# A change to a kernel

A Trainium2 kernel in raw Bass. Each change is traced through the code before it is run; then its result is given, and at the end why.

## The inputs

From the reference program:

~~~python
D_MODEL = 1024
BATCH = 1
SEQ = 512
DEPTH = 1
CHUNK = 64
N_HEADS = D_MODEL // 128
HEAD_DIM = 64
ATT_W = N_HEADS * HEAD_DIM
Q_BLOCK = 128
CONV_C = D_MODEL // 2
CONV_K = 31
PEER_HEADS = 8
PEER_DK = 128
PEER_DHALF = PEER_DK // 2
N_KEYS = 128
N_EXPERTS = N_KEYS * N_KEYS
PEER_TOPK = 16
PEER_BLOCK = 128
ALPHA = (2.0 * DEPTH) ** 0.25
BETA = (8.0 * DEPTH) ** -0.25
LN_EPS = 1e-5
SPLIT_SIZES = (ATT_W, ATT_W, ATT_W, N_HEADS, CONV_C, CONV_C, D_MODEL, D_MODEL)
IN_WIDTH = int(sum(SPLIT_SIZES))
kernel_name = "hybrid_fox_conformer_peer_block"
_drawn_inputs = setup_inputs
def setup_inputs(seed: int = 0) -> dict:
    key = jax.random.key(seed)
    ks = jax.random.split(key, 24)
    f32 = jnp.float32
    nrm = lambda k, shp: jax.random.normal(k, shp, f32)
    L, D = DEPTH, D_MODEL
    return {
        "x": nrm(ks[0], (BATCH, SEQ, D)),
        "c": nrm(ks[1], (BATCH, D)),
        "w_mod": nrm(ks[2], (L, D, 6 * D)) * (0.5 * D ** -0.5),
        "b_mod": nrm(ks[3], (L, 6 * D)) * 0.02,
        "w_in": nrm(ks[4], (L, D, IN_WIDTH)) * D ** -0.5,
        "b_f": jax.random.uniform(ks[5], (L, N_HEADS), f32, 1.0, 5.0),
        "conv_w": nrm(ks[6], (L, CONV_K, CONV_C)) * CONV_K ** -0.5,
        "conv_b": nrm(ks[7], (L, CONV_C)) * 0.02,
        "conv_ln_g": 1.0 + 0.02 * nrm(ks[8], (L, CONV_C)),
        "conv_ln_b": 0.02 * nrm(ks[9], (L, CONV_C)),
        "w_attn_out": nrm(ks[10], (L, ATT_W, D)) * (ATT_W ** -0.5 * BETA),
        "w_conv_out": nrm(ks[11], (L, CONV_C, D)) * (CONV_C ** -0.5 * BETA),
        "w_out": nrm(ks[12], (L, D, D)) * (D ** -0.5 * BETA),
        "ln1_g": 1.0 + 0.02 * nrm(ks[13], (L, D)),
        "ln1_b": 0.02 * nrm(ks[14], (L, D)),
        "peer_wq": nrm(ks[15], (L, D, PEER_HEADS * PEER_DK)) * D ** -0.5,
        "peer_sub_keys": nrm(ks[16], (L, 2, N_KEYS, PEER_DHALF)) * PEER_DHALF ** -0.5,
        "peer_u": nrm(ks[17], (L, N_EXPERTS, D)) * D ** -0.5,
        "peer_v": nrm(ks[18], (L, N_EXPERTS, D)) * BETA,
        "ln2_g": 1.0 + 0.02 * nrm(ks[19], (L, D)),
        "ln2_b": 0.02 * nrm(ks[20], (L, D)),
    }
def setup_inputs(seed=0):
    import zlib
    import numpy as np
    out = dict(_drawn_inputs(seed))
    spreads = {}
    factors = {'conv_b': 3.061, 'conv_ln_g': 3.967, 'conv_ln_b': 4.261, 'ln2_g': 2.835, 'ln2_b': 2.949}
    for name, (base, spread) in spreads.items():
        noise = np.random.default_rng([zlib.crc32(name.encode()), seed]).standard_normal(out[name].shape)
        drawn = base * np.exp(spread * noise) if base else spread * noise
        out[name] = __import__('jax').numpy.asarray(drawn.astype(out[name].dtype))
    for name, factor in factors.items():
        out[name] = (out[name] * factor).astype(out[name].dtype)
    return out
~~~

## The kernel

This version passes the check below. Parts that the changes do not touch are left out, as marked.

~~~python
from contextlib import ExitStack
import concourse.bass as bass
from concourse import mybir
F32 = mybir.dt.float32
F32R = mybir.dt.float32r
I32 = mybir.dt.int32
U32 = mybir.dt.uint32
ALU = mybir.AluOpType
ACT = mybir.ActivationFunctionType
AX = mybir.AxisListType.X
P = 128
D = 1024
T = 512
KD = D // P
TT = T // P
HEADS = 8
DH = 64
AW = HEADS * DH
AT = AW // P
CC = 512
CT = CC // P
TAPS = 31
PH = 8
NK = 128
# ... lines 25 to 29 left out
HALF = D // 2
# ... lines 31 to 34 left out
FIRST = 3
DOTTED = (0, 3, 6, 7)
BY_ROWS = ((1, 2), (4, 5))
# ... lines 38 to 52 left out
LISTED = [pair for part in PAIRS for pair in part]
NCAND = len(LISTED)
RANKS = TOPK // len(RECTS)
WITHIN = [sum(len(part) for part in PAIRS[:g + 1]) for g in range(len(RECTS))]
# ... lines 57 to 70 left out
WIDE = 8
# ... lines 72 to 99 left out
def spread(total, step, start, end):
    if step < start or step >= end:
        return 0
    return (step - start + 1) * total // (end - start) - (step - start) * total // (end - start)
DOT_AT = [spread(SLOTS - sum(DOT_F), n, 0, BOTH) for n in range(CH)]
OWN_AT = [spread(SLOTS, n, ROWS_FROM, ROWS_TO) for n in range(CH)]
assert len(DOT_F) == FILL and sum(DOT_F) + sum(DOT_AT) == SLOTS and sum(OWN_AT) == SLOTS
def low_target(n):
    if n < DEEP_FROM:
        return min(n + VR - 1, DEEP_FROM + VR - 1)
    if n == DEEP_FROM:
        return DEEP_FROM + VR
    if n >= ROWS_TO + 2:
        return min(CH - 1, n + DEEP - 1 + 2 * (n - ROWS_TO - 1))
    return n + DEEP - 1
def raw_target(n):
    if n < DEEP_FROM - 2:
        return n + 2 * VR - 1
    return min(CH - 1, DEEP_FROM + DEEP - 1 if n < DEEP_FROM else low_target(n) + DEEP)
SEARCHING = ((0, 1, 2, 3, 4, 5, 7), (0, 1, 2, 3, 4, 5, 7), (4, 5, 7, 8), (4, 5))
LOWS = ((1, 1, 1, 1, 1, 1, 1, 1, 1, 1, 1, 1, 0, 1, 0, 1), (1, 3, 3, 2, 2, 2, 2, 1, 1, 1, 1, 1, 1, 1, 1, 3))
LAID = TD - 1
BUFS = 4
SEL_UNIT, GATE_LEAD = 12, 4
GATE_UNIT = [KD * GATE_LEAD + b * KD * (STEPS[2] - GATE_LEAD) // NBT for b in range(NBT)]
EXP_STEP = (11, 11, 22, 22)
# ... lines 126 to 132 stand in the diff
        def sb(name, shape, dt, kb):
            return nc.alloc_sbuf_tensor_at(name, shape, dt, offset=base + int(kb * KB))
        def sem(name):
            return ctx.enter_context(nc.semaphore(name))
        bank = [ctx.enter_context(nc.psum_tensor(f"bank{i}", [P, 512], F32)) for i in range(8)]
        act_hi = sb("act_hi", [P, KD, T], F32R, 0)
        act_lo = sb("act_lo", [P, KD, T], F32R, 16)
        raw = sb("raw", [P, RAW, D], F32, 32)
        whi = sb("whi", [P, SPL, D], F32R, 48)
        wlo = sb("wlo", [P, SPL, D], F32R, 60)
        whi0 = sb("whi0", [P, D], F32R, 141)
        wlo0 = sb("wlo0", [P, D], F32R, 145)
        xres = sb("xres", [P, TT, D], F32, 72)
        prob = sb("prob", [P, 1280], F32, 72)
        probT = sb("probT", [P, TT, T], F32, 77)
        qa = sb("qa", [DH + 2, HEADS, T], F32, 88)
        ka = sb("ka", [DH + 2, HEADS, T], F32, 104)
        att_hi = sb("att_hi", [P, AT, T], F32R, 88)
        att_lo = sb("att_lo", [P, AT, T], F32R, 96)
        cvn_hi = sb("cvn_hi", [P, CT, T], F32R, 104)
        cvn_lo = sb("cvn_lo", [P, CT, T], F32R, 112)
        vals = sb("vals", [P, TT, AW], F32, 120)
        sg = sb("sg", [P, 2, T], F32, 128)
        rows1 = sb("rows1", [P, 3, D], F32, 120)
        hc = sb("hc", [P, CT, T + TAPS - 1], F32, 132)
        conv = sb("conv", [P, CT, T], F32, 141)
        ga = sb("ga", [P, KD, T], F32, 149)
        gb = sb("gb", [P, KD, T], F32, 165)
        xn = sb("xn", [P, TT, D], F32, 149)
        uraw = sb("uraw", [P, KD, T], F32, 165)
        attT = sb("attT", [P, AT, T], F32, 181)
        frow = sb("frow", [HEADS, 4, T], F32, 189)
        cs = sb("cs", [P, D], F32, 197)
        modn = [sb(f"modn{i}", [P, KD, HALF], F32, 88 + 16 * i) for i in range(len(BY_ROWS))]
        wo_hi = sb("wo_hi", [P, 4, D], F32R, 88)
        wo_lo = sb("wo_lo", [P, 4, D], F32R, 104)
# ... lines 169 to 174 stand in the diff
        qT = sb("qT", [P, PH, T], F32, 72)
        gelz = sb("gelz", [P, PS, TN], F32, 88)
        gelz2 = sb("gelz2", [P, GS - PS, TN], F32, 184)
        x2s = sb("x2s", [P, D], F32, 100)
        sc2 = sb("sc2", [P, 2 * PH, NK], F32, 112)
        stage = sb("stage", [P, 2, NK, TB], F32, 120)
        eq = sb("eq", [P, 2, TOPK * NCAND], F32, 192)
        selT = sb("selT", [P, 3, P], F32, 199)
        one = [sb(f"one{i}", [P, 2, WIDE, NK], F32, 152 + 8 * i) for i in range(BUFS)]
        selS = sb("selS", [P, SLOTS], I32, 190)
        selW = sb("selW", [P, SLOTS], F32, 190.5)
        zeros = sb("zeros", [P, HALF], F32, 132)
        ring = sb("ring", [P, RING, D], F32, 152)
        acc = sb("acc", [P, TT, D], F32, 184)
        gring = sb("gring", [P, 2, NTB, 4, TB], F32, 72)
        wf = sb("wf", [P, 2, TN], F32, 84)
        vhi = sb("vhi", [P, VR, D], F32R, 104)
        vlo = sb("vlo", [P, VR, D], F32R, 116)
        eh = sb("eh", [P, EW, TN], F32R, 128)
        el = sb("el", [P, EW, TN], F32R, 134)
        vraw = sb("vraw", [P, VR, D], F32, 140)
        vraw2 = sb("vraw2", [P, MORE, D], F32, 96)
        vhi2 = sb("vhi2", [P, MORE, D], F32R, 64)
        vlo2 = sb("vlo2", [P, MORE, D], F32R, 88)
        vhi3 = sb("vhi3", [P, EW, D], F32R, 152)
# ... lines 200 to 209 left out
        def small(name, shape, dt):
            n = 4
            for s in shape[1:]:
                n *= s
            t = nc.alloc_sbuf_tensor_at(name, shape, dt, offset=base + cur[0])
            cur[0] += (n + 31) // 32 * 32
            return t
        ident = small("ident", [P, P], F32)
        iota = small("iota", [P, NK], F32)
        consts = small("consts", [P, P], F32)
# ... lines 220 to 229 left out
        own_g = small("own_g", [P, SLOTS], F32)
        own_a = small("own_a", [P, SLOTS], F32)
        tokI = small("tokI", [P, 2], I32)
        tokF = small("tokF", [P, 3], F32)
        assert cur[0] <= nc.sbuf_usable_end - base, cur[0]
        mask = sb("mask", [P, T], F32, 85.5)
        keys = sb("keys", [P, 2 * NK], F32, 104)
        both_of = sb("both_of", [P, 2 * PH, 2, TOPK], F32, 105)
        sv, sif = both_of[:, 0:PH], both_of[:, PH:2 * PH]
        si = sb("si", [P, PH, 2, TOPK], U32, 107)
        cv = sb("cv", [P, PH, TOPK], F32, 108)
        pos = sb("pos", [P, PH, TOPK], U32, 108.5)
        posf = sb("posf", [P, PH, TOPK], F32, 109)
        sel = sb("sel", [P, 2, PH, TOPK], F32, 109.5)
        gsum = sb("gsum", [P, 2, PH], F32, 110.5)
        selI = sb("selI", [P, 2, P], I32, 111)
        cand_all = sb("cand_all", [P, 2 * PH, NCAND], F32, 184)
        cand, ecand = cand_all[:, 0:PH], cand_all[:, PH:2 * PH]
        cand2 = sb("cand2", [P, PH, NCAND], F32, 188)
        gates_flat = nc.dram_tensor("gates_by_key", [NTB * P * NK * TB, 1], F32, kind="Internal").ap()
        gates_dram = gates_flat.rearrange("(p q b f) o -> p q b (f o)", p=P, q=NK // 4, b=NTB)
        gel_dram = nc.dram_tensor("gelu_ahead", [SPILL // 4, P, 4, TN], F32, kind="Internal").ap()
        x1_dram = nc.dram_tensor("x_after_first", [TT, P, D], F32, kind="Internal").ap()
        small_in = sem("small_in")
        x_in = [sem(f"x_in{t}") for t in range(TT)]
# ... lines 255 to 261 stand in the diff
        raw_in = [sem(f"raw_in{i}") for i in range(RAW)]
        raw_free = sem("raw_free")
        blk_hi = sem("blk_hi")
        blk_mm = sem("blk_mm")
        dch = sem("dch")
        ach = sem("ach")
        pch = sem("pch")
        const_r = sem("const_r")
        mask_r = sem("mask_r")
        cs_r = sem("cs_r")
        var_r = sem("var_r")
        dev_r = sem("dev_r")
        xn_r = sem("xn_r")
        xT_mm = sem("xT_mm")
        mod_r = sem("mod_r")
        u_raw = sem("u_raw")
        a_hi = sem("a_hi")
        a_lo = sem("a_lo")
        z_act = sem("z_act")
        z_dve = sem("z_dve")
        f_log = sem("f_log")
        f_exp = sem("f_exp")
        f_ready = sem("f_ready")
        aug_in = sem("aug_in")
        v_act = sem("v_act")
        v_dve = sem("v_dve")
# ... lines 288 to 407 left out
        def pv_bank(half, t):
            return bank[2 + TD * half + t]
        def chunk(n):
            return (n + SPILL) % CH
        TILES = list(range(C0, V0)) + list(range(F0, Y0))
        z_bank = {n: ((n - C0) % 4 if n < V0 else (n - F0) % 3 if n < G0 else (n - G0) % 3) for n in TILES}
        by_dve = [n for n in TILES if n == F0 or (n < V0 and (n - C0) % 2 == 0)]
        by_act = [n for n in TILES if n not in by_dve]
        def z_wait(pe, n):
            last = [m for m in TILES if m < n and z_bank[m] == z_bank[n]]
            if last:
                m = last[-1]
                if m in by_dve:
                    pe.wait_ge(z_dve, by_dve.index(m) + 1)
                else:
                    pe.wait_ge(z_act, by_act.index(m) + 1)
        def tri(q):
            return P * q * (q + 1) // 2
        v_chunk = v_tab.rearrange("(c e) d -> c e d", e=P)
        def on_pool(c):
            return any(c - c0 - 2 in steps for c0, steps in zip(S_AT, SEARCHING))
        def low_before(c):
            theirs = sum(on_pool(i) for i in range(c))
            return c - theirs, theirs
        block = ctx.enter_context(nc.Block())
# ... lines 433 to 446 stand in the diff
            for n in range(FIRST):
                sp.dma_start(raw[:, n, :], wblk[n]).then_inc(raw_in[n], 16)
            for i in range(3):
                load_early(i)
            load_natural(1)
            load_early(3)
            def stream(s):
                kind, n = STREAM[s]
                if s >= RAW:
                    sp.wait_ge(raw_free, s - RAW + 1)
                sp.dma_start(raw[:, s % RAW, :], w_modt[n] if kind == "mod" else wblk[n]).then_inc(raw_in[s % RAW], 16)
            for s in range(FIRST, len(STREAM)):
                stream(s)
            sp.wait_ge(const_r, 5)
            for side in range(2):
                sp.dma_start(keys[side * DH:(side + 1) * DH, side * NK:(side + 1) * NK],
                             keys_t[side]).then_inc(small_in, 16)
            def load_u(c):
                vector, pool_own = low_before(c - RAW + 1)
                need(sp, u_lo, vector)
                need(sp, u_lo_pool, pool_own)
                if c < RAW:
                    sp.wait_ge(raw_free, len(STREAM) - (len(STREAM) - 1 - c) % RAW)
                sp.dma_start(raw[:, c % RAW, :], u_t[c]).then_inc(u_in[c % RAW], 16)
            def load_v(n):
# ... lines 472 to 482 left out
            def zero(z):
                per = NK // 4 // ZEROS
                sp.dma_start(gates_dram[:, z * per:(z + 1) * per, 0:P // TB, :].rearrange("p q b f -> p q (b f)"),
                             zeros[:].unsqueeze(1).broadcast_to([P, per, HALF])).then_inc(zero_out, 16)
# ... lines 487 to 518 left out
            for n in range(CH - EW):
# ... lines 520 to 528 left out
                if n == XFIN_STEP:
# ... lines 530 to 533 left out
                    for i in range(2):
                        sp.dma_start(rows2[:, 1 + i, :], rows[2 + i:3 + i].broadcast_to([P, D])).then_inc(fin_in, 16)
# ... lines 536 to 539 left out
            for half in range(2):
                sp.wait_ge(y_r, half + 2)
                cut = slice(half * HALF, (half + 1) * HALF)
# ... lines 543 to 545 left out
        def _(pool):
            ch = Chain(pool, pch)
            ch.link(nc.gpsimd.memset(ident[:], 0.0))
            ch.link(nc.gpsimd.affine_select(out=ident[:], in_=ident[:], compare_op=ALU.not_equal, fill=1.0,
# ... lines 550 to 553 left out
            nc.gpsimd.memset(consts[:], 1.0 / CC).then_inc(const_r, 1)
            pool.wait_ge(rows_mm, len(BY_ROWS))
# ... lines 556 to 573 left out
            for i in range(2):
                pool.dma_start(rows1[:, 1 + i, :], rows[i:i + 1].broadcast_to([P, D])).then_inc(row_in, 16)
# ... lines 576 to 580 left out
            def gather(j):
# ... lines 582 to 588 left out
                pool.indirect_dma_start(
                    out=ring[:, j % RING, :], out_offset=None, in_=u_tab,
# ... lines 591 to 617 left out
            def own_gather(j):
# ... lines 619 to 622 left out
                pool.indirect_dma_start(
                    out=ring[:, j % RING, :], out_offset=None, in_=v_tab,
# ... lines 625 to 631 left out
        @block.scalar
        def _(act):
            ch = Chain(act, ach)
            def hi(n):
                s = AT_STREAM[("w", n)]
                act.wait_ge(raw_in[s % RAW], 16 * (s // RAW + 1))
                if O0 + 4 <= n < W0:
                    act.wait_ge(blk_mm, O0)
                elif W0 <= n < W0 + SPL:
                    act.wait_ge(blk_mm, O0 + 4)
                else:
                    need(act, blk_mm, n - SPL + 1 if n > SPL else 0)
                nc.scalar.activation(w_parts(n)[0][:, :], raw[:, s % RAW, :], ACT.Copy).then_inc(blk_hi, 1)
            def root(done, ts=slice(0, TT)):
                act.wait_ge(var_r, done)
                nc.scalar.activation(sq[:, 1, ts], sq[:, 0, ts], ACT.Sqrt).then_inc(dev_r, 1)
            def modulated(sh, sc, first, biased):
                for i, kd in enumerate(TURN if first == 0 else range(KD)):
                    act.wait_ge(mod_r, biased + (i if first == 0 else 0) + 1)
                    act.wait_ge(xT_mm, first + i + 1)
                    xT = bank[FIRST + i % 4] if first == 0 else bank[kd]
                    nc.scalar.activation(uraw[:, kd, :], xT[:, :], ACT.Identity,
                                         scale=modc[:, sc + kd:sc + kd + 1],
                                         bias=modc[:, sh + kd:sh + kd + 1]).then_inc(u_raw, 1)
                    act.wait_ge(u_raw, first + i + 1)
                    nc.scalar.activation(act_hi[:, kd, :], uraw[:, kd, :], ACT.Copy).then_inc(a_hi, 1)
# ... lines 658 to 666 stand in the diff
                scaled(xn, xres, t).then_inc(xa_r, 1)
            for n in range(FIRST):
                hi(n)
            modulated(0, 8, 0, 0)
            hi(FIRST)
            for n in range(G0):
                if n > 1:
                    hi(n + 2)
                if n >= Q0:
                    act.wait_ge(blk_mm, n + 1)
                    dst = qa if n < K0 else ka
                    for r in range(2):
                        ins = nc.scalar.activation(dst[0:DH, 2 * ((n - Q0) % 4) + r, :],
                                                   bank[z_bank[n]][r * DH:(r + 1) * DH, :], ACT.Copy,
                                                   scale=-DH ** -0.5 if n < K0 else 1.0)
                    ins.then_inc(z_act, 1)
                if n == Q0:
                    act.wait_ge(f_log, 1)
                    ch.link(nc.scalar.activation(frow[:, 3, :], frow[:, 2, :], ACT.Abs))
                    ch.link(nc.scalar.activation(frow[:, 3, :], frow[:, 3, :], ACT.Exp, scale=-1.0))
                    nc.scalar.activation(frow[:, 3, :], frow[:, 3, :], ACT.Ln, bias=1.0).then_inc(f_exp, 1)
                elif n == F0 - 1:
                    act.wait_ge(blk_mm, F0)
                    for t in range(2):
                        nc.scalar.activation(vals[:, t, :], bank[4 + t][:, :], ACT.Copy).then_inc(v_act, 1)
# ... lines 692 to 696 left out
            def exp_tile(h, q):
                act.wait_ge(nmax, 4 * h + q + 1)
                w = P * (q + 1)
                nc.scalar.activation(prob[:, tri(q):tri(q) + w], bank[4 + q % 2][:, 0:w], ACT.Exp,
                                     scale=-1.0, bias=att_s[:, 1, q:q + 1], accum_out=att_s[:, 2, q:q + 1]).then_inc(p_exp, 1)
            def probs_T(h, q):
                act.wait_ge(pT_mm, 4 * h + q + 1)
                nc.scalar.activation(probT[:, 0:q + 1, q * P:(q + 1) * P],
                                     bank[6 + q % 2][:, 0:P * (q + 1)].rearrange("p (k c) -> p k c", c=P),
                                     ACT.Copy).then_inc(pT_sb, 1)
            def head_out(h):
                act.wait_ge(o_mm, h + 1)
                nc.scalar.activation(attT[(h % 2) * DH:(h % 2 + 1) * DH, h // 2, :], bank[3][0:DH, :],
                                     ACT.Copy).then_inc(o_sb, 1)
# ... lines 711 to 715 left out
            def att_part(i):
                act.wait_ge(o_sb, 2 * i + 2)
                nc.scalar.activation(att_hi[:, i, :], attT[:, i, :], ACT.Copy).then_inc(part_hi, 1)
# ... lines 719 to 745 left out
            nc.scalar.activation(rbc[:, 2, :], rbc[:, 1, :], ACT.Exp, scale=-0.5).then_inc(conv_s, 1)
            hi(Y0 + 4)
            for i in range(CT):
                act.wait_ge(conv_y, i + 1)
                nc.scalar.activation(conv[:, i, :], conv[:, i, :], ACT.Silu, bias=convv[:, 2, i:i + 1],
                                     scale=convv[:, 1, i:i + 1]).then_inc(conv_a, 1)
                act.wait_ge(conv_a, i + 1)
                nc.scalar.activation(cvn_hi[:, i, :], conv[:, i, :], ACT.Copy).then_inc(part_hi, 1)
            hi(Y0 + 5)
            for j in range(4):
                hi(Y0 + 6 + j)
                for m in (2 * j, 2 * j + 1):
                    act.wait_ge(m_raw, m + 1)
                    nc.scalar.activation(act_hi[:, m, :], ga[:, m, :], ACT.Copy).then_inc(a_hi, 1)
# ... lines 760 to 784 left out
            for n in range(W0, NBLK):
# ... lines 786 to 788 left out
                nc.scalar.activation(qT[:, n - W0, :], bank[(n - W0) % 2][:, :], ACT.Copy).then_inc(z_act, 1)
                if n == W0:
                    act.wait_ge(xs_mm, 1)
                    for half in range(2):
                        nc.scalar.activation(x2s[:, half * HALF:(half + 1) * HALF], bank[2 + half][:, :],
                                             ACT.Copy).then_inc(xs_r, 1)
            def part_u(c):
                act.wait_ge(u_in[c % RAW], 16 * (c // RAW + 1))
                need(act, u_mm, c - SPL + 1)
                nc.scalar.activation(whi[:, c % SPL, :], raw[:, c % RAW, :], ACT.Copy).then_inc(u_hi, 1)
# ... lines 799 to 813 left out
            def gates(l, b):
# ... lines 815 to 822 left out
                nc.scalar.activation(stage[:, s, :, t0:t0 + TOK].rearrange("p i t -> p t i"),
                                     bank[2 + b % 2][:, :].rearrange("p (t i) -> p t i", t=TOK),
                                     ACT.Copy).then_inc(gt_sb, 1)
# ... lines 826 to 843 left out
            def part_w(n):
# ... lines 845 to 849 left out
                nc.scalar.activation(e_parts(n)[0], wf[:, n % 2, :], ACT.Copy).then_inc(w_hi, 1)
            def part_v(n):
# ... lines 852 to 861 left out
                nc.scalar.activation(v_parts(n)[0], row, ACT.Copy).then_inc(v_hi, 1)
# ... lines 863 to 888 left out
            for i, t in enumerate((TD, 0, 1, 2)):
                if i:
                    root(6 + i, slice(t, t + 1))
                if t in (TD, 1):
                    act.wait_ge(scale_r, 4 + i)
                    nc.scalar.activation(acc[:, t, :], acc[:, t, :], ACT.Copy,
                                         scale=sq[:, 2, t:t + 1]).then_inc(xa_r, 1)
        @block.vector
        def _(dve):
# ... lines 898 to 903 left out
            def entry():
# ... lines 905 to 907 left out
                if kind == "mod":
                    nc.vector.scalar_tensor_tensor(out=raw[:, s % RAW, :], in0=raw[:, s % RAW, :], scalar=1.0,
                                                   in1=cs[:], op0=ALU.mult, op1=ALU.mult,
# ... lines 911 to 917 left out
            def bn(src, t, i):
                return nc.vector.bn_stats(stats[:, t, i, :], src[:, t, i * HALF:(i + 1) * HALF])
# ... lines 920 to 950 left out
                nc.vector.tensor_tensor(act_lo[:, kd, :], uraw[:, kd, :], act_hi[:, kd, :].bitcast(F32),
                                        ALU.subtract).then_inc(a_lo, 1)
            def bias(m, n, one):
                link(nc.vector.tensor_tensor(modc[:, m:m + n], modc[:, m:m + n], bmod[:, m:m + n], ALU.add))
                if one:
                    link(nc.vector.tensor_scalar(modc[:, m:m + n], modc[:, m:m + n], 1.0, None, ALU.add))
            def early(i, j):
                m = DOTTED[i] + KD * j
                dve.wait_ge(early_in[i], 16)
                return nc.vector.scalar_tensor_tensor(out=early_w[i][:, j, :], in0=early_w[i][:, j, :], scalar=1.0,
                                                      in1=cs[:], op0=ALU.mult, op1=ALU.mult,
                                                      accum_out=modc[:, m:m + 1])
            def with_bias(kd, last):
                link(last)
                both = modc[:, kd:kd + KD + 1:KD]
                nc.vector.tensor_tensor(both, both, bmod[:, kd:kd + KD + 1:KD], ALU.add).then_inc(mod_r, 1)
            def rows_out(i):
                dve.wait_ge(rows_mm, i + 1)
                nc.vector.tensor_copy(mrows[:], bank[7][:, :]).then_inc(rows_sb, 1)
            def turned_in(i):
                kd = BY_ROWS[i][0]
                dve.wait_ge(turned, i + 1)
                four = [v.rearrange("p (s k) -> p s k", s=2) for v in (modc[:, 0:2 * KD], bmod[:, 0:2 * KD], bank[7][:, 0:4])]
                nc.vector.tensor_tensor(four[0][:, :, kd:kd + 2], four[2], four[1][:, :, kd:kd + 2],
                                        ALU.add).then_inc(mod_r, 2)
# ... lines 976 to 987 stand in the diff
            dve.wait_ge(small_in, 64)
            link(nc.vector.tensor_scalar(bmod[:, 8:16], bmod[:, 8:16], 1.0, None, ALU.add))
            def first_low(i):
                kd = TURN[i]
                dve.wait_ge(a_hi, i + 1)
                nc.vector.tensor_tensor(act_lo[:, kd, :], uraw[:, kd, :], act_hi[:, kd, :].bitcast(F32),
                                        ALU.subtract).then_inc(a_lo, 1)
            rows_out(0)
            turned_in(0)
            until(0)
            first_low(0)
            first_low(1)
            until(FIRST - 1)
            early(0, 0)
            with_bias(0, early(0, 1))
            early(1, 0)
            first_low(2)
            with_bias(3, early(1, 1))
            early(2, 0)
            first_low(3)
            with_bias(6, early(2, 1))
            rows_out(1)
            turned_in(1)
            first_low(4)
            early(3, 0)
# ... lines 1013 to 1061 left out
            def score_max(h, q):
                dve.wait_ge(s_mm, 4 * h + q + 1)
                w = P * (q + 1)
                nc.vector.tensor_tensor_reduce(out=bank[4 + q % 2][:, 0:w], in0=bank[4 + q % 2][:, 0:w],
                                               in1=mask[:, T - w:T], scale=1.0, scalar=-NEG, op0=ALU.add,
# ... lines 1067 to 1098 left out
            def diagonals(dst, m0):
                for m in range(KD):
                    last = nc.vector.tensor_scalar(dst[:, m, :], ident[:], modc[:, m0 + m:m0 + m + 1], None, ALU.mult)
# ... lines 1102 to 1148 left out
            def gate_row(dst, banks, n):
                dve.wait_ge(g_mm, n)
                for half in range(2):
                    last = nc.vector.tensor_scalar(dst[:, half * HALF:(half + 1) * HALF], bank[banks + half][:, :],
                                                   float(CC), 1.0, ALU.mult, ALU.add)
# ... lines 1154 to 1159 left out
            def gate_bank(t, half):
                cut = slice(half * HALF, (half + 1) * HALF)
                if t < TT - 1:
                    dve.wait_ge(o1_mm, (TT - 1) * half + t + 1)
                else:
                    dve.wait_ge(blk_mm, O0 + 4 * half + 4)
                return nc.vector.tensor_tensor(outg[:, t, cut], bank[4 * half + t][:, :], rows1[:, 0, cut], ALU.mult)
            def plus_x(t, half):
                cut = slice(half * HALF, (half + 1) * HALF)
                return nc.vector.scalar_tensor_tensor(out=xres[:, t, cut], in0=xres[:, t, cut], scalar=ALPHA,
                                                      in1=outg[:, t, cut], op0=ALU.mult, op1=ALU.add,
                                                      accum_out=stats[:, t, half, 0:1])
# ... lines 1172 to 1279 left out
            def select(s):
# ... lines 1281 to 1298 left out
                if s == 0:
# ... lines 1300 to 1304 left out
                    link(nc.vector.tensor_scalar(sel[:, 1, :, :], sel[:, 1, :, :], float(TB), None, ALU.mult))
                    nc.vector.scalar_tensor_tensor(out=sif[:, :, 0, :], in0=sel[:, 0, :, :], scalar=float(4 * TN),
                                                   in1=sel[:, 1, :, :], op0=ALU.mult, op1=ALU.add)
                    link(nc.vector.tensor_scalar(sif[:, :, 1, :], sif[:, :, 1, :], float(NK * TN), tokF[:, 2:3],
                                                 ALU.mult, ALU.add))
                else:
                    link(nc.vector.tensor_scalar(sif[:, :, 0, :], sif[:, :, 0, :], float(NK), None, ALU.mult))
                off = 0
                for a, na, b, nb in [rect for part in RECTS for rect in part]:
                    shape = [P, 2 * PH, na, nb]
                    last = nc.vector.tensor_tensor(
                        cand_all[:, :, off:off + na * nb].rearrange("p g (a b) -> p g a b", b=nb),
                        both_of[:, :, 0, a:a + na].unsqueeze(3).broadcast_to(shape),
                        both_of[:, :, 1, b:b + nb].unsqueeze(2).broadcast_to(shape), ALU.add)
# ... lines 1319 to 1327 left out
                nc.vector.tensor_tensor(cv[:], cv[:], gsum[:, 1, :].unsqueeze(2).broadcast_to([P, PH, TOPK]),
                                        ALU.subtract).then_inc(gate_sub, 1)
                def piece(i):
                    g, h0, nh = PIECES[i]
                    shape = [P, nh, RANKS, WITHIN[g]]
                    eqs = eq[:, i % 2, 0:nh * RANKS * WITHIN[g]].rearrange("p (h k c) -> p h k c", h=nh, k=RANKS)
                    return shape, eqs, slice(h0, h0 + nh), slice(g * RANKS, (g + 1) * RANKS)
                def compare(i):
                    shape, eqs, hs, ks = piece(i)
                    nc.vector.tensor_tensor(eqs, posf[:, hs, ks].unsqueeze(3).broadcast_to(shape),
                                            iota[:, 0:shape[3]].unsqueeze(1).unsqueeze(1).broadcast_to(shape),
                                            ALU.is_equal).then_inc(eq_r, 1)
                def numbered(i):
                    shape, eqs, hs, ks = piece(i)
                    dve.wait_ge(eq_r, NP * s + (i + 1))
                    nc.vector.tensor_tensor(eqs, eqs, ecand[:, hs, 0:shape[3]].unsqueeze(2).broadcast_to(shape),
                                            ALU.mult).then_inc(eqm_r, 1)
                def summed(i):
                    shape, eqs, hs, ks = piece(i)
# ... lines 1347 to 1364 left out
                last = nc.vector.tensor_tensor(to, sel[:, 1, :, :],
                                               gsum[:, 1, :].unsqueeze(2).broadcast_to([P, PH, TOPK]), ALU.mult)
# ... lines 1367 to 1380 left out
            def one_hots(l, o):
                shape = [P, WIDE, NK]
# ... lines 1383 to 1388 left out
                keys_of = iota[:].unsqueeze(1).broadcast_to(shape)
                link(nc.vector.tensor_tensor(row[:, 1], selT[:, 0, part].unsqueeze(2).broadcast_to(shape), keys_of,
                                             ALU.is_equal))
                nc.vector.tensor_tensor(row[:, 0], selT[:, 1, part].unsqueeze(2).broadcast_to(shape), keys_of,
                                        ALU.is_equal)
                nc.vector.tensor_tensor(row[:, 1], row[:, 1], selT[:, 2, part].unsqueeze(2).broadcast_to(shape),
# ... lines 1395 to 1398 left out
            link(nc.vector.tensor_scalar(tokF[:, 2:3], tokF[:, 1:2], float(4 * TB), tokF[:, 0:1],
# ... lines 1400 to 1425 left out
            def gated(t, half):
                cut = slice(half * HALF, (half + 1) * HALF)
                if half == 1 or t < TD - 1:
                    dve.wait_ge(pv_mm, (TD - 1) * half + t + 1)
                else:
                    dve.wait_ge(v_mm, CH)
                nc.vector.tensor_tensor(acc[:, t, cut], pv_bank(half, t)[:, :], rows2[:, 0, cut],
                                        ALU.mult).then_inc(pv_add, 1)
            def last_sum(t, half):
                cut = slice(half * HALF, (half + 1) * HALF)
                dve.wait_ge(pv_add, TD * half + t + 1)
                link(nc.vector.scalar_tensor_tensor(out=xfin[:, t, cut], in0=xfin[:, t, cut], scalar=ALPHA,
                                                    in1=acc[:, t, cut], op0=ALU.mult, op1=ALU.add))
                return bn(xfin, t, half)
# ... lines 1440 to 1453 left out
            def own_sum(half):
                cut = slice(half * HALF, (half + 1) * HALF)
# ... lines 1456 to 1459 left out
                return bn(xfin, TD, half)
# ... lines 1461 to 1516 left out
            for half in range(2):
                finished(xfin, acc, rows2, TD - 1, slice(half * HALF, (half + 1) * HALF)).then_inc(y_r, 1)
        @block.tensor
        def _(pe):
            mm = nc.tensor.matmul
            def three(o, wh, wl, mh, ml, start, stop):
                mm(o, wh, mh, start=start, stop=False)
                mm(o, wh, ml, start=False, stop=False)
                return mm(o, wl, mh, start=False, stop=stop)
            def turn(kd, ts, into):
                for t in ts:
                    last = nc.tensor.transpose(into[:, t * P:(t + 1) * P], xn[:, t, kd * P:(kd + 1) * P], ident[:])
# ... lines 1529 to 1562 left out
            def rows_block(n, b, o0, blocks=1, tile_done=None):
                for i in range(blocks):
                    low_ready(n + i)
                for t in range(TT):
                    for kk in range(2 * blocks):
                        kd = 2 * b + kk
                        s = (n + kk // 2) % SPL
                        w = slice(kk % 2 * HALF, (kk % 2 + 1) * HALF)
                        c = slice(t * P, (t + 1) * P)
                        last = three(bank[o0 + t][:, :], act_hi[:, kd, c], act_lo[:, kd, c],
                                     whi[:, s, w], wlo[:, s, w], kd == 0, kd == KD - 1)
                    if t < TT - 1 and tile_done is not None:
                        last.then_inc(tile_done, 1)
                last.then_inc(blk_mm, blocks)
            def first_products(i):
                kd = TURN[i]
                pe.wait_ge(a_lo, i + 1)
                for n in range(FIRST):
                    if i == 0:
                        low_ready(n)
                    w = slice(kd * P, (kd + 1) * P)
                    high, low = w_parts(n)
                    last = three(bank[n][:, :], high[:, w], low[:, w], act_hi[:, kd, :], act_lo[:, kd, :],
                                 i == 0, i == KD - 1)
                    if i == KD - 1:
                        last.then_inc(blk_mm, 1)
            def late_turn(i):
                pe.wait_ge(u_raw, i - 3)
                turn(TURN[i], range(TT), bank[FIRST + i % 4])
# ... lines 1592 to 1599 stand in the diff
                last.then_inc(rows_mm, 1)
            def mod_columns(i):
                pe.wait_ge(rows_sb, i + 1)
                for j in range(4):
# ... lines 1604 to 1612 stand in the diff
            pe.wait_ge(xa_r, 2)
            for i in range(4):
                turn(TURN[i], (2, 3), bank[FIRST + i])
            for i in range(2):
                first_products(i)
                late_turn(4 + i)
            first_products(2)
            mod_rows(1)
            first_products(3)
            mod_columns(1)
            for i in range(4, KD):
                if i < 6:
                    late_turn(i + 2)
                first_products(i)
            for n in range(FIRST, G0):
                if V0 <= n < F0:
                    rows_block(n, n - V0, 4)
                else:
                    z_wait(pe, n)
                    tile(n, bank[z_bank[n]][:, :])
            def scores(h, q):
                pe.wait_ge(z_act, by_act.index(K0 + h // 2) + 1)
                need(pe, p_exp, 4 * h + q - 1)
                w = P * (q + 1)
                mm(bank[4 + q % 2][:, 0:w], qa[:, h, q * P:(q + 1) * P], ka[:, h, 0:w],
                   start=True, stop=True).then_inc(s_mm, 1)
            def prob_T(h, q):
                pe.wait_ge(p_norm, 4 * h + q + 1)
                need(pe, pT_sb, 4 * h + q - 1)
                for k in range(q + 1):
                    last = nc.tensor.transpose(bank[6 + q % 2][:, k * P:(k + 1) * P],
                                               prob[:, tri(q) + k * P:tri(q) + (k + 1) * P], ident[:])
                last.then_inc(pT_mm, 1)
            def attend(h):
                pe.wait_ge(pT_sb, 4 * h + 4)
                need(pe, o_sb, h)
                for k in range(TT):
                    last = mm(bank[3][0:DH, k * P:T], vals[:, k, h * DH:(h + 1) * DH], probT[:, k, k * P:T],
# ... lines 1651 to 1684 left out
            for i in range(CT):
                last = mm(bank[4][:, :], consts[:], conv[:, i, :], start=(i == 0), stop=(i == CT - 1))
# ... lines 1687 to 1689 left out
            for i in range(CT):
                pe.wait_ge(conv_q, i + 1)
                last = mm(bank[5][:, :], consts[:], hc[:, i, 0:T], start=(i == 0), stop=(i == CT - 1))
# ... lines 1693 to 1699 left out
            def gate_row(dg, banks, n):
                pe.wait_ge(g_dg, n)
                for half in range(2):
                    last = mm(bank[banks + half][:, :], consts[:],
                              dg[:, 4 * half:4 * half + 4, :].rearrange("p m c -> p (m c)"), start=True, stop=True)
                last.then_inc(g_mm, 1)
            def rows_by_tile():
                for t in range(TT):
                    c = slice(t * P, (t + 1) * P)
                    for kd in range(KD):
                        if t == 0 and kd % 2 == 0:
                            low_ready(O0 + 4 + kd // 2)
                        w = slice(kd % 2 * HALF, (kd % 2 + 1) * HALF)
# ... lines 1713 to 1729 left out
            for kd in range(KD):
                last = nc.tensor.transpose(bank[2 + kd // 4][:, kd % 4 * P:(kd % 4 + 1) * P], uraw[:, kd, 0:P], ident[:])
# ... lines 1732 to 1750 left out
            def retrieval_scores(s):
                t = ORDER[s]
                need(pe, sc_read, s)
                for h in range(PH):
                    last = mm(bank[4 + h // 2][:, (h % 2) * 256:(h % 2 + 1) * 256], qT[:, h, t * P:(t + 1) * P],
                              keys[:], start=True, stop=True)
                last.then_inc(sc_mm, 1)
            def sel_T(s):
# ... lines 1759 to 1762 left out
                for i, r in enumerate((0, 1) if ORDER[s] else (1,)):
                    src = sel[:, r, :, :].rearrange("p h k -> p (h k)")
                    last = nc.tensor.transpose(bank[2][:, i * P:(i + 1) * P], src, ident[:])
                last.then_inc(selT_mm, 1)
            def token_gates(l, b):
# ... lines 1768 to 1773 left out
                for j in range(TOK):
                    i = n % 2 * TOK + j
                    last = mm(bank[2 + b % 2][:, j * NK:(j + 1) * NK], row[:, 0, i, :], row[:, 1, i, :],
# ... lines 1777 to 1796 left out
            def second_product(n, halves):
# ... lines 1798 to 1800 left out
                for half in halves:
                    d = slice(half * HALF, (half + 1) * HALF)
                    ends = half == 0 and n == CH - 1
                    for t in range(TD):
                        c = slice(t * P, (t + 1) * P)
                        last = three(pv_bank(half, t)[:, :], eh_n[:, c], el_n[:, c], high[:, d], low[:, d], n == 0, ends)
# ... lines 1807 to 1816 left out
            for t in range(TD):
                c = slice(t * P, (t + 1) * P)
                for n in range(CH - TAIL, CH):
                    (high, low), (eh_n, el_n) = v_parts(n), e_parts(n)
                    last = three(pv_bank(1, t)[:, :], eh_n[:, c], el_n[:, c], high[:, HALF:], low[:, HALF:],
                                 False, n == CH - 1)
                last.then_inc(pv_mm, 1)
def kernel(**inputs):
    import numpy as np
    import concourse.bacc as _bacc
    from concourse import mybir as _mybir
    from concourse.bass_utils import run_bass_kernel_spmd as _run
    a = {k: np.asarray(v) for k, v in inputs.items()}
    def tiles(w):
        return w.reshape(KD, P, -1, P).transpose(2, 1, 0, 3).reshape(-1, P, D)
    def branch(w):
        return w.reshape(AT, P, 4, 2, P).transpose(2, 1, 3, 0, 4).reshape(4, P, D)
    w_in = a["w_in"][0]
    o = [0, AW, 2 * AW, 3 * AW, 3 * AW + HEADS]
    ca, cbc = o[4], o[4] + CC
    gates = cbc + CC
    wv = w_in[:, o[2]:o[3]].reshape(4, 2, P, AW).transpose(0, 2, 1, 3).reshape(4, P, D)
    pairs = np.stack([tiles(w_in[:, ca:cbc]), tiles(w_in[:, cbc:gates])], 1).reshape(2 * CT, P, D)
    branches = np.concatenate([branch(a["w_attn_out"][0]), branch(a["w_conv_out"][0])])
    w_out = a["w_out"][0].reshape(4, 2, P, 2, HALF).transpose(3, 0, 2, 1, 4).reshape(8, P, D)
    wblk = np.concatenate([
        pairs, wv, tiles(w_in[:, o[3]:o[3] + P]), tiles(w_in[:, o[0]:o[1]]), tiles(w_in[:, o[1]:o[2]]),
# ... lines 1844 to 1850 stand in the diff
        "b_modc": a["b_mod"][0].reshape(MODT, P).T,
        "w_modt": a["w_mod"][0].T.reshape(MODT, P, D),
        "wblk": wblk,
        "b_fc": a["b_f"][0][:, None],
        "conv_wc": a["conv_w"][0].reshape(TAPS, CT, P).transpose(2, 1, 0),
        "conv_vec": np.stack([a["conv_b"][0], a["conv_ln_g"][0], a["conv_ln_b"][0]]).reshape(3, CT, P).transpose(2, 0, 1),
        "keys_t": a["peer_sub_keys"][0].transpose(0, 2, 1),
        "u_t": a["peer_u"][0].reshape(CH, P, KD, P).transpose(0, 3, 2, 1).reshape(CH, P, D),
        "u_tab": a["peer_u"][0],
        "v_tab": a["peer_v"][0],
        "rows": np.stack([a["ln1_g"][0], a["ln1_b"][0], a["ln2_g"][0], a["ln2_b"][0]]),
    }
    nc = _bacc.Bacc("TRN2", target_bir_lowering=False, num_devices=1)
    feeds, args = {}, []
    for name, arr in arrays.items():
        arr = np.ascontiguousarray(arr)
        feeds[f"in_{name}_dram"] = arr
        args.append(nc.dram_tensor(f"in_{name}_dram", arr.shape, _mybir.dt.from_np(arr.dtype), kind="ExternalInput").ap())
    args.append(nc.dram_tensor("out_0_dram", (T, D), F32, kind="ExternalOutput").ap())
    build(nc, *args)
    r = _run(nc, [feeds], core_ids=[0])
    return r.results[0]["out_0_dram"].reshape(1, T, D)
~~~

## The check

Each version is built for the chip and then run in the instruction-level simulator with its race detector on. The run must end, and the outputs must be finite and agree with the reference within bounds. A version can fail by a data race, a semaphore race, a deadlock, NaN or inf, wrong values, a read of memory that it has not written, or a refusal by the build. The simulator fills memory that was never written with NaN and refuses most reads of bytes that still belong to an earlier tile.

## Change 1, to the kernel above

~~~diff
--- before.py
+++ after.py
@@ -126,7 +126,7 @@
 SCATTERS = ((1,) * 6 + (20,), (1, 4, 1, 48), (1, 0))
 ZEROS = 16
 assert [sum(n) for n in LOWS] == [STEPS[0], STEPS[2]]
-def build(nc, x, cb, ccol, w_modn, b_modc, w_modt, wblk, b_fc, conv_wc, conv_vec, keys_t, u_t, u_tab, v_tab, rows, out):
+def build(nc, x, ccol, w_modn, b_modc, w_modt, wblk, b_fc, conv_wc, conv_vec, keys_t, u_t, u_tab, v_tab, rows, out):
     with ExitStack() as ctx:
         KB = 1024
         base = (nc.sbuf_base + 31) // 32 * 32
@@ -169,6 +169,7 @@
         early_w = [sb(f"early_w{i}", [P, 2, D], F32, at) for i, at in enumerate((181, 189, 120, 128))]
         cwide = sb("cwide", [P, KD, QUAD], F32, 136)
         cside = sb("cside", [P, KD], F32, 137)
+        dgc = sb("dgc", [P, KD, P], F32, 165)
         strips = sb("strips", [P, 1], F32, 137.5)
         mrows = sb("mrows", [P, HALF], F32, 179)
         rbc = sb("rbc", [P, 4, T], F32, 189)
@@ -255,7 +256,9 @@
         early_in = [sem(f"early_in{i}") for i in range(len(DOTTED))]
         c_in = sem("c_in")
         wide_r = sem("wide_r")
-        modn_in = [sem(f"modn_in{i}") for i in range(len(BY_ROWS))]
+        dgc_r = sem("dgc_r")
+        cs_mm = sem("cs_mm")
+        modn_in = [sem(f"modn_in{i}") for i in range(2 * len(BY_ROWS))]
         rows_mm = sem("rows_mm")
         rows_sb = sem("rows_sb")
         turned = sem("turned")
@@ -433,14 +436,14 @@
         @block.sync
         def _(sp):
             sp.dma_start(cside[:], ccol).then_inc(c_in, 16)
-            sp.dma_start(cs[:], cb.broadcast_to([P, D])).then_inc(c_in, 16)
             for t in range(TT):
                 sp.dma_start(xres[:, t, :], x[t * P:(t + 1) * P, :]).then_inc(x_in[t], 16)
             def load_early(i):
                 sp.dma_start(early_w[i][:], w_modt[DOTTED[i]:DOTTED[i] + KD + 1:KD].rearrange("m p d -> p m d")
                              ).then_inc(early_in[i], 16)
             def load_natural(i):
-                sp.dma_start(modn[i][:], w_modn[i]).then_inc(modn_in[i], 16)
+                for k in range(0, KD, 4):
+                    sp.dma_start(modn[i][:, k:k + 4, :], w_modn[i, :, k:k + 4, :]).then_inc(modn_in[2 * i + k // 4], 16)
             load_natural(0)
             for dst, src in ((bmod[:], b_modc), (bf[:], b_fc), (convw[:], conv_wc), (convv[:], conv_vec)):
                 sp.dma_start(dst, src).then_inc(small_in, 16)
@@ -658,9 +661,12 @@
             def scaled(dst, src, t):
                 return nc.scalar.activation(dst[:, t, :], src[:, t, :], ACT.Identity, scale=sq[:, 2, t:t + 1],
                                             bias=sq[:, 3, t:t + 1])
-            act.wait_ge(c_in, 32)
+            act.wait_ge(c_in, 16)
             nc.scalar.activation(cside[:], cside[:], ACT.Silu).then_inc(cs_r, 1)
-            nc.scalar.activation(cs[:], cs[:], ACT.Silu).then_inc(cs_r, 1)
+            for half in range(2):
+                act.wait_ge(cs_mm, half + 1)
+                nc.scalar.activation(cs[:, half * HALF:(half + 1) * HALF], bank[FIRST + half][:, :], ACT.Copy,
+                                     scale=float(CC)).then_inc(cs_r, 1)
             root(1)
             act.wait_ge(scale_r, 1)
             for t in (2, 3):
@@ -976,12 +982,15 @@
             dve.wait_ge(cs_r, 1)
             nc.vector.tensor_copy(cwide[:], cside[:].unsqueeze(2).broadcast_to([P, KD, QUAD])).then_inc(wide_r, 1)
             dve.wait_ge(const_r, 1)
+            shape = [P, KD, P]
+            nc.vector.tensor_tensor(dgc[:], ident[:].unsqueeze(1).broadcast_to(shape),
+                                    cside[:].unsqueeze(2).broadcast_to(shape), ALU.mult).then_inc(dgc_r, 1)
             nc.vector.tensor_reduce(out=strips[:], in_=ident[:, 0:P:QUAD], axis=AX, op=ALU.add).then_inc(wide_r, 1)
             for t in range(TT):
                 dve.wait_ge(x_in[t], 16)
                 bn(xres, t, 0)
                 last = bn(xres, t, 1)
-            dve.wait_ge(cs_r, 2)
+            dve.wait_ge(cs_r, 3)
             scales(last, 1)
             scaled(xn, xres, 0)
             scaled(xn, xres, 1).then_inc(xn_r, 1)
@@ -1592,8 +1601,8 @@
             def mod_rows(i):
                 if i:
                     pe.wait_ge(mod_r, 2)
-                pe.wait_ge(modn_in[i], 16)
                 for pair in range(0, KD, 4):
+                    pe.wait_ge(modn_in[2 * i + pair // 4], 16)
                     for j in range(4):
                         last = mm(bank[7][j * QUAD:(j + 1) * QUAD, :], cwide[:, pair + j, :], modn[i][:, pair + j, :],
                                   start=pair == 0, stop=pair == KD - 4)
@@ -1604,9 +1613,14 @@
                     last = mm(bank[7][:, j:j + 1], mrows[:, j * P:(j + 1) * P], strips[:], start=True, stop=True)
                 last.then_inc(turned, 1)
             pe.wait_ge(const_r, 1)
+            pe.wait_ge(dgc_r, 1)
+            for half in range(2):
+                mm(bank[FIRST + half][:, :], consts[:], dgc[:, 4 * half:4 * half + 4, :].rearrange("p m c -> p (m c)"),
+                   start=True, stop=True).then_inc(cs_mm, 1)
             pe.wait_ge(wide_r, 2)
             mod_rows(0)
             pe.wait_ge(xn_r, 1)
+            pe.wait_ge(cs_r, 3)
             for i in range(4):
                 turn(TURN[i], (0, 1), bank[FIRST + i])
             mod_columns(0)
@@ -1844,7 +1858,6 @@
         tiles(w_in[:, gates:]), branches, w_out, tiles(a["peer_wq"][0])])
     arrays = {
         "x": a["x"][0],
-        "cb": a["c"],
         "ccol": a["c"].reshape(KD, P).T,
         "w_modn": a["w_mod"][0].reshape(KD, P, 6, KD, P)[:, :, 0:2].transpose(3, 1, 0, 2, 4)[[k for p in BY_ROWS for k in p]].reshape(
             len(BY_ROWS), 2, P, KD, 2, P).transpose(0, 2, 3, 4, 1, 5).reshape(len(BY_ROWS), P, KD, HALF),
~~~

### Trace

1. The diff, hunk by hunk.
 - `build` drops `cb`, and the host dict drops `"cb"`.
 - New SBUF tile `dgc` [P, KD, P] F32 at 165 KB.
 - New semaphores `dgc_r` and `cs_mm`; `modn_in` grows from 2 to 4.
 - SP: the broadcast load of `cs` is removed, and each `modn[i]` load splits into two DMAs on separate semaphores.
 - ACT: `c_in` wait 32 becomes 16; the Silu of `cs` becomes two Copies from banks 3 and 4, each incrementing `cs_r`.
 - DVE: one added `tensor_tensor` writes `dgc`; the `cs_r` wait becomes 3.
 - PE: `mod_rows` waits per half; two matmuls write banks 3 and 4; `cs_r` 3 is awaited before the first transposes.

2. Arguments. The dict order is now x, ccol, w_modn, b_modc, w_modt and onward, ending in rows, then out. The signature is x, ccol, w_modn, b_modc, w_modt and onward. Positions match, and no printed line still uses `cb` (`cbc` in the host code is a separate name).

3. Values in `cs`. `ccol` is `c.reshape(KD, P).T`, so `cside[p, k]` is silu(c[128k+p]). `dgc[p, k, c]` is `ident[p, c] * cside[p, k]`. The matmul with `consts` (all 1/512) gives, on every output partition, column 128k+c equal to cside[c, k]/512. Half 0 covers k 0 to 3, columns 0 to 511; half 1 covers k 4 to 7, columns 512 to 1023. ACT multiplies by `float(CC)` = 512. Both factors are powers of two, so the scaling is exact, and each sum has one nonzero term. `cs` gets silu(c) on all 128 partitions, as before.

4. Legality. Each product is [128,128] by [128,512] F32 and fills exactly one 2 KiB bank. ACT reads PSUM and writes SBUF. The DVE product has two SBUF inputs, both starting at partition 0, so the Trainium skill's quadrant hang on VectorE inputs does not arise. Broadcast shapes are [P, 8, 128] on both sides.

5. Does `dgc` sit on live bytes? It takes 8*128*4 = 4096 bytes, 165 to 169 KB. Early neighbours are `xn` 149 to 165, `mrows` 179 to 181, `early_w` 181 to 197 and 120 to 136, `cwide` at 136, `modn` 88 to 120, `whi0`/`wlo0` 141 to 149, and `cs` 197 to 201. Only `uraw` (165 to 181) overlaps among early users. Its first write is in `modulated`, on ACT, after ACT has passed `act.wait_ge(cs_mm, 2)`, which PE's second matmul raises. Both reads of `dgc` are therefore finished. The later users, such as `gb`, `one` and `ring`, come behind this phase.

6. Is `dgc` written from ready inputs? DVE waits `cs_r` 1, whose first increment is the `cside` Silu, then `const_r` 1 before reading `ident`. The `ident` memset and affine_select are each under `ch.link` on Pool, ahead of the printed `consts` memset. `dgc_r` is attached to the product itself, and PE waits `dgc_r` 1.

7. Is `consts` written before PE reads it? This is a new early read. The writer is `nc.gpsimd.memset(consts[:], 1.0 / CC).then_inc(const_r, 1)`, and PE waits `const_r` 1. Does that count mean this memset, or an earlier increment in the left-out lines 550 to 553? Every printed increment of `const_r` before `rows_mm` is this one. The total of 5 awaited by SP can be reached by increments in left-out lines, but they are not shown. If a left-out line increments first, value 1 would not cover `consts`, and this would be a race. On the printed lines the wait covers it; the doubt remains as a risk.

8. Banks 3 and 4. PE writes them, then `cs_mm` reaches 1 and 2. ACT reads bank 3 after 1 and bank 4 after 2. The Trainium skill says colliding accesses concern one bank and quadrant; PE writes bank 4 while ACT reads bank 3, which differ. `mod_rows(0)` meanwhile writes bank 7. The next writes to banks 3 and 4 are the `turn` calls into `bank[FIRST + i]`, after `pe.wait_ge(cs_r, 3)`. ACT's increments are 1 for `cside`, 2 for bank 3 and 3 for bank 4, so value 3 means both reads ended. The first-stage transposes overwrite the old values.

9. `cs` readers. The printed users, `early` and `entry` on DVE, come after `dve.wait_ge(cs_r, 3)`. With the old value 2, half 1 would have been uncovered; the edit closes that. All `cs_r` increments are on ACT in order, so no wait can be met by another engine's increment.

10. `c_in`. One DMA now adds 16, and the one printed wait asks for 16. The DMA full count confirms `cside` has landed.

11. `modn_in`. For i = 0, k = 0 uses index 0 and k = 4 uses 1; for i = 1 they use 2 and 3. In `mod_rows`, pair 0 waits 2i and pair 4 waits 2i+1. Pair 0 reads slices 0 to 3, pair 4 slices 4 to 7, the same four that each DMA carries. Each semaphore has one DMA, so counts cannot mix. Pool's reuse of the `modn` bytes still hangs on `rows_mm` 2, raised after both halves are multiplied.

12. Deadlock. The chain is DMA c_in, ACT Silu (`cs_r` 1), DVE `cwide` and `dgc`, PE matmuls, ACT copies (`cs_r` 3), then DVE `scales`. DVE produces `dgc` before its own wait for 3. PE needs `dgc_r` before `wide_r` 2, and DVE raises both without needing PE. ACT waits for `cs_mm` before `root(1)`, and PE reaches its matmuls without `var_r` or `xn_r`. SP depends on none of these. No cycle forms.

13. Forecast. The arithmetic, overlap with `uraw`, bank reuse and counts all close. The riskiest new access is PE's early read of `consts`, which the printed `.then_inc(const_r, 1)` with `pe.wait_ge(const_r, 1)` closes unless a left-out increment precedes it. The version is expected to pass, with a data race on `consts` as the main alternative.

Verdict before the run: it passes the check (chance of passing: 66 in 100).

### Result

The version passed the check. It also gave the right result on a Trainium2 chip.

## Why change 1 passed

A near version failed with a semaphore race:

~~~text
SemaphoreRace: PE (I-9117) waits for semaphore $113 modn_in0 >= 16, which can be met by SP (I-165) (incremented it to 16) and also by SP (I-166) (incremented it to 32): on hardware the wait may pass after either.
~~~

From that version to this one:

~~~diff
--- before.py
+++ after.py
@@ -127,5 +127,5 @@
 ZEROS = 16
 assert [sum(n) for n in LOWS] == [STEPS[0], STEPS[2]]
-def build(nc, x, cb, ccol, w_modn, b_modc, w_modt, wblk, b_fc, conv_wc, conv_vec, keys_t, u_t, u_tab, v_tab, rows, out):
+def build(nc, x, ccol, w_modn, b_modc, w_modt, wblk, b_fc, conv_wc, conv_vec, keys_t, u_t, u_tab, v_tab, rows, out):
     with ExitStack() as ctx:
         KB = 1024
@@ -259,5 +259,5 @@
         dgc_r = sem("dgc_r")
         cs_mm = sem("cs_mm")
-        modn_in = [sem(f"modn_in{i}") for i in range(len(BY_ROWS))]
+        modn_in = [sem(f"modn_in{i}") for i in range(2 * len(BY_ROWS))]
         rows_mm = sem("rows_mm")
         rows_sb = sem("rows_sb")
@@ -444,5 +444,5 @@
             def load_natural(i):
                 for k in range(0, KD, 4):
-                    sp.dma_start(modn[i][:, k:k + 4, :], w_modn[i, :, k:k + 4, :]).then_inc(modn_in[i], 16)
+                    sp.dma_start(modn[i][:, k:k + 4, :], w_modn[i, :, k:k + 4, :]).then_inc(modn_in[2 * i + k // 4], 16)
             load_natural(0)
             for dst, src in ((bmod[:], b_modc), (bf[:], b_fc), (convw[:], conv_wc), (convv[:], conv_vec)):
@@ -1603,5 +1603,5 @@
                     pe.wait_ge(mod_r, 2)
                 for pair in range(0, KD, 4):
-                    pe.wait_ge(modn_in[i], 4 * pair + 16)
+                    pe.wait_ge(modn_in[2 * i + pair // 4], 16)
                     for j in range(4):
                         last = mm(bank[7][j * QUAD:(j + 1) * QUAD, :], cwide[:, pair + j, :], modn[i][:, pair + j, :],
@@ -1859,5 +1859,4 @@
     arrays = {
         "x": a["x"][0],
-        "cb": a["c"],
         "ccol": a["c"].reshape(KD, P).T,
         "w_modn": a["w_mod"][0].reshape(KD, P, 6, KD, P)[:, :, 0:2].transpose(3, 1, 0, 2, 4)[[k for p in BY_ROWS for k in p]].reshape(
~~~

The easiest place to break is the split load of `modn[i]`. Each half, `modn[i][:, k:k + 4, :]`, is its own DMA, and `mod_rows` begins on slices 0 to 3 before slices 4 to 7 need to be there.

The near version let both DMAs add 16 to `modn_in[i]` and waited for `4 * pair + 16`, which is 16 and then 32. The message says that PE's wait for `modn_in0` >= 16 can be met by SP (I-165) and also by SP (I-166). So value 16 did not name the first half. The Trainium skill's DMA page gives the rule: DMAs in flight that share a semaphore can fill each other's count, since their engines finish independently.

Here `modn_in[2 * i + k // 4]` gives indices 0, 1, 2 and 3, one DMA each. `pe.wait_ge(modn_in[2 * i + pair // 4], 16)` asks for the full count of exactly the half that is read next.

The new route to `cs` is also ordered. `dgc_r` precedes the two matmuls and `cs_mm` precedes each copy. `cs_r` 3 precedes both the DVE readers of `cs` and the transposes that overwrite banks 3 and 4. `uraw` overwrites `dgc` only after ACT has passed `cs_mm` 2.

The trace in hindsight. The forecast was right. One sentence of step 12 is too broad. Step 11 decided it: four semaphores, one DMA each, and pairs 0 and 4 wait on the index that carries their own slices. Steps 5, 8 and 9 closed the byte overlap, the bank reuse and the count of 3. Step 7's doubt about an earlier `const_r` increment rested on left-out lines; the simulator's race detector found nothing there. In step 12, "SP depends on none of these" holds only for the early loads: later SP waits on `raw_free` in `stream`, with increments in left-out lines, and at the end on `y_r`, which DVE raises. The pass shows that no deadlock arose from them.

To carry over. When one DMA is split so that a consumer can start on the first part, check that parts in flight together each have their own semaphore, because a partial count on one they share does not say which part has landed.
